# A change to a kernel

A Trainium2 kernel in raw Bass. Each change is traced through the code before it is run; then its result is given, and at the end why.

## The inputs

From the reference program:

~~~python
D_MODEL = 1024
BATCH = 1
SEQ = 512
DEPTH = 2
CHUNK = 64
Q_BLOCK = 128
RMS_EPS = 1e-6
ROPE_THETA = 500000.0
MLA_ROPE_THETA = 10000.0
MACARON_WEIGHT = 0.5
N_MOD = 9
D_FF = 2816
FOX_HEADS = 8
FOX_HD = 64
FOX_GATE_BIAS = 3.0
DSA_HEADS = 8
DSA_HD = 64
DSA_ROT = DSA_HD // 4
IDX_HEADS = 4
IDX_HD = 64
IDX_ROT = IDX_HD // 4
DSA_TOPK_MAX = 256
MLA_HEADS = 8
MLA_NOPE = 128
MLA_ROPE = 64
MLA_V = 128
MLA_Q_LORA = 384
MLA_KV_LORA = 256
MLA_DOWN = MLA_Q_LORA + MLA_KV_LORA + MLA_ROPE
HYB_SIZES = (FOX_HEADS * FOX_HD, FOX_HEADS * FOX_HD, FOX_HEADS * FOX_HD, FOX_HEADS,
             DSA_HEADS * DSA_HD, DSA_HEADS * DSA_HD, DSA_HEADS * DSA_HD,
             IDX_HEADS * IDX_HD, IDX_HEADS, IDX_HD)
HYB_IN = sum(HYB_SIZES)
HYB_OUT = FOX_HEADS * FOX_HD + DSA_HEADS * DSA_HD
N_EVEN = (DEPTH + 1) // 2
N_ODD = DEPTH // 2
D_FF_2 = 4 * D_MODEL
EPS = 1e-6
NEG_BIG = -1e30
M_HEADS = 4
M_DIM = D_MODEL // 16
M_WIDTH = M_HEADS * M_DIM
M_CONV = 4
M_CHUNK = 128
def setup_inputs(seed=0):
    out = dict(first_inputs(seed))
    for name, value in second_inputs(seed + 1).items():
        if name != "x":
            out[name + "_2"] = value
    return out
def setup_inputs(seed=0):
    import zlib
    import numpy as np
    out = dict(_drawn_inputs(seed))
    spreads = {}
    factors = {'norm_g': 5.083,
     'fox_b_f': 3.504,
     'mla_q_norm': 8.0,
     'mla_kv_norm': 8.0,
     'mlstm_norm_g_2': 8.0,
     'diff_q_norm_g_2': 7.515,
     'diff_k_norm_g_2': 7.57,
     'diff_subln_g_2': 4.37,
     'hgrn_lb_param_2': 3.283,
     'hgrn_norm_g_2': 8.0}
    for name, (base, spread) in spreads.items():
        noise = np.random.default_rng([zlib.crc32(name.encode()), seed]).standard_normal(out[name].shape)
        drawn = base * np.exp(spread * noise) if base else spread * noise
        out[name] = __import__('jax').numpy.asarray(drawn.astype(out[name].dtype))
    for name, factor in factors.items():
        out[name] = (out[name] * factor).astype(out[name].dtype)
    return out
~~~

## The kernel

This version passes the check below. Parts that the changes do not touch are left out, as marked.

~~~python
import math
from contextlib import ExitStack
import numpy as np
import concourse.bass as bass
from concourse import mybir
F32 = mybir.dt.float32
F32R = mybir.dt.float32r
I32 = mybir.dt.int32
U32 = mybir.dt.uint32
ALU = mybir.AluOpType
ACT = mybir.ActivationFunctionType
AX = mybir.AxisListType
P = 128
T = 512
NB = T // P
# ... lines 16 to 27 left out
FOX_H = 8
DSA_H = 8
# ... lines 30 to 32 left out
RING = 4
# ... lines 34 to 38 left out
N_ADA = DEPTH * N_MOD * D // 256
# ... lines 40 to 89 left out
class Place:
    def __init__(self, eng, sems):
        self.eng, self.sems = eng, sems
        self.slab = self.group = self.ada = 0
# ... lines 94 to 96 left out
        self.rope = self.unit = self.prob = self.head = self.duo = self.slot = 0
# ... lines 98 to 103 left out
    def passed(self, name, n=1):
        self.seen[name] = self.seen.get(name, 0) + n
    def groups_taken(self):
        if self.group:
            self.eng.wait_ge(self.sems("lin_taken0"), (self.group + 1) // 2)
        if self.group > 1:
            self.eng.wait_ge(self.sems("lin_taken1"), self.group // 2)
    def chunk_final(self, c, per):
        g = self.group - DC // per + c // per
        if self.group:
            self.eng.wait_ge(self.sems(f"lin_taken{g % 2}"), g // 2 + 1)
class Fresh:
    def __init__(self, high, first, late=0, gates=None):
        self.high, self.first, self.late, self.gates = high, first, late, gates
def at(value, it, per):
    return value if isinstance(it, int) else it * per + value
HYB_ORDER = (8, 9, 4, 5, 6, 7, 0, 1, 2, 3)
IN_ORDER = (3, 4, 5, 6, 8, 7, 0, 1, 9, 2)
# ... lines 122 to 127 stand in the diff
    with ExitStack() as ctx:
        sems = {}
        def s(name):
            if name not in sems:
                sems[name] = ctx.enter_context(nc.semaphore(name))
            return sems[name]
        place = {}
        def sb(name, shape, dt=F32):
            place[name] = -(-place.get("end", nc.sbuf_base) // 32) * 32
# ... lines 137 to 143 left out
        big = sb("big", [P, 32, T])
        wk = sb("wk", [P, 6, T])
        tabs = sb("tabs", [P, 4, T])
        ring = sb("ring", [P, RING, SLAB])
        S = sb("S", [P, 2, T])
        E = sb("E", [P, 4, T])
# ... lines 150 to 159 left out
        rt = sb("rt", [P, T])
        rstd = sb("rstd", [P, T])
        sq = sb("sq", [P, 2, T])
        st = sb("st", [P, 64])
        stat = sb("stat", [P, 4, 4])
# ... lines 165 to 178 left out
        tmpf = tmp[:, :, :].rearrange("p a b -> p (a b)")
# ... lines 180 to 185 left out
        LP = [ctx.enter_context(nc.psum_tensor(f"LP{i}", [P, 2, T], F32)) for i in range(2)]
        XBS = ctx.enter_context(nc.psum_tensor("XB", [P, 4, T], F32))
        XB = [XBS[:, i, :] for i in range(4)]
# ... lines 189 to 219 left out
        def latent_squares(c):
            return Z[:, c, :] if c < 4 else tmpf[:, 1024:1536]
        AD = tmp[:, :, :].rearrange("p a (b t) -> p (a b) t", t=T)
        OD = [tabs[:, 0:3, :].rearrange("p a b -> p (a b)").rearrange("p (j t) -> p j t", j=2),
              wk[:, 0:3, :].rearrange("p a b -> p (a b)").rearrange("p (j t) -> p j t", j=2)]
        def cc(name, a=0, n=None):
            t, (o, wd) = (cst, COFF[name]) if name in COFF else (cst2, COFF2[name])
            return t[:, o + a:o + (wd if n is None else a + n)]
        rt4 = st[:, 54:58]
        R = tabs[:, 3, :]
        mean4, first4 = st[:, 0:4], st[:, 8:12]
        def square_home(c, late, second=False):
            if second:
                return tabs[:, 2 + c % 2, :] if c else rt[:, :]
            return sq[:, c % 2, :] if c else rstd[:, :] if late else sqa
        def square_bank(c):
            return XB[2 + c % 2][:, :] if 0 < c < DC - 2 else square_home(c, False)
        def root4(b=0, n=1):
            return st[:, 58 + b:58 + b + n]
        def cum_tile(hh):
            return u[:, hh, :] if hh >= 4 else (rt[:, :], rstd[:, :], tabs[:, 0, :], tabs[:, 1, :])[hh]
        def hyb_row(i):
            return (sq[0:8, 0, :], sq[0:8, 1, :], rt[0:8, :])[i]
        gate_logs = XB[0][0:8, :]
# ... lines 244 to 249 stand in the diff
        def ones_row(rows, n=T):
            return cc("ones", 0, 1)[rows, :].to_broadcast([rows.stop - rows.start, n])
# ... lines 252 to 261 left out
        mv = [vals(MV + 2 * i, 256) for i in range(3)] + [tmpf[:, 0:1024].rearrange("p (t c) -> p t c", c=256)]
# ... lines 263 to 305 left out
        def beside(pl, name):
            n, _, ada = WIDTH[name]
            return min(ada, N_ADA - (UP0 + 1) - pl.ada) if ada else 0
        def ada_batch(pl):
            first, end = pl.cols, UP0 + pl.ada + (UP0 + 1 + pl.ada == N_ADA)
# ... lines 311 to 316 left out
        SLAB_ORDER = {"hyb": HYB_ORDER, "in0": IN_ORDER, "in1": IN_ORDER}
# ... lines 318 to 329 left out
        def _(sp):
            pl = Place(sp, s)
            def load_ada(a, it):
# ... lines 333 to 337 left out
                src = w["ada"][a] if isinstance(it, int) else w["ada"][it * RING + a]
                sp.dma_start(ada_in[:, a % 2, :], src).then_inc(s(f"ada_in{a % 2}"), 16)
# ... lines 340 to 362 left out
            for name, n, width, _, _ in ORDER:
# ... lines 364 to 371 left out
                def load(k, it):
                    slab = pl.slab + k
                    if slab >= RING:
                        sp.wait_ge(s("lin_done"), at(slab - RING + 1, it, RING))
                        src = w[name][SLAB_ORDER[name][k] if name in SLAB_ORDER else k] if isinstance(it, int) \
# ... lines 377 to 392 left out
        def _(pe):
# ... lines 394 to 402 left out
            def linear(name, kind, src, after=None, fresh=None, amid=None):
# ... lines 404 to 411 left out
                def body(k, it):
                    slab, group = pl.slab + k, pl.group + k
# ... lines 414 to 514 left out
            def mixed(name):
                ready = set()
                def src(c):
# ... lines 518 to 522 left out
            def input_of(high):
                def src(c):
# ... lines 525 to 537 left out
            def hidden_src(n, per=1):
                first, high, low = pl.low, big_r[:, 0:n, :], big_r[:, n:2 * n, :]
                pl.low += n // per
                used = set()
                def src(c):
# ... lines 543 to 547 left out
            def ffn(up, down):
                src, fresh = norm(u_hi1, up == "gu00")
# ... lines 550 to 553 left out
            def rotate(chunks, weights):
                for i, c in enumerate(chunks):
                    if pl.rope + i >= 2:
                        pe.wait_ge(s("rope_done"), pl.rope + i - 1)
                    mm(XB[1 + (pl.rope + i) % 2][:, :], weights, big[:, c, :]).then_inc(s("rot_done"), 1)
                pl.rope += len(chunks)
            def diff_attention(l, score, val, beside):
                n_units = DIFF_H * NB
                u0, p0, h0 = 2 * l * n_units, pl.prob, pl.head
                for n in range(n_units + 3):
                    if n < n_units:
                        hh, qb = divmod(n, NB)
# ... lines 566 to 580 left out
                    if n >= 3:
                        i = n - 3
                        hh, qb = divmod(i, NB)
                        if qb == 0 and h0 + hh >= 2:
                            pe.wait_ge(s("o_taken"), h0 + hh - 1)
# ... lines 586 to 592 left out
            def attention(heads, score, val, hd):
                per = P // hd
                n_units = heads * NB
                pe.wait_ge(s("rope_done"), pl.rope)
                u0, p0, h0 = pl.unit, pl.prob, pl.head
                for n in range(n_units + 3):
                    if n < n_units:
                        hh, qb = divmod(n, NB)
# ... lines 601 to 603 left out
                        score(hh, qb, XB[k % 2]).then_inc(s("scores_done"), 1)
# ... lines 605 to 613 left out
                    if n >= 3:
                        i = n - 3
                        hh, qb = divmod(i, NB)
# ... lines 617 to 651 left out
            src, fresh = norm(u_hi1)
            def index_products(first):
                pe.wait_ge(s("rope_done"), 3)
                pe.wait_ge(s("iw_taken"), 1)
                pe.wait_ge(s("cum_ready"), 1)
                for n in range(first, first + 2):
                    qb, i = n // IDX_H + 1, n % IDX_H
                    if n >= 2:
                        pe.wait_ge(s("idx_used"), n - 1)
                    mm(idx_bank(n), big[half(i), IQ + i // 2, blk(qb)],
                       big[half(i), IK, 0:(qb + 1) * P]).then_inc(s("idx_done"), 1)
# ... lines 663 to 669 stand in the diff
                    mm(bank[:, :], cc("ident")[0:8, first + i:first + i + 1].to_broadcast([8, P]),
# ... lines 671 to 690 stand in the diff
                    mm(banks[j][:, 0:W], big[half(j), FQ + g, blk(qb)], big[half(j), FK + g, 0:W], stop=False)
                for j in range(2):
                    mm(banks[j][:, d], cc("ident"), masks[:, P:2 * P], start=False)\
                        .then_inc(s("duo_scores"), 1)
            def dsa_scores(g, qb, banks):
                W = (qb + 1) * P
                for j in range(2):
                    mm(banks[j][:, 0:W], big[half(j), DQ + g, blk(qb)], big[half(j), DK + g, 0:W])\
                        .then_inc(s("duo_scores"), 1)
            def duo_attention(pairs, scores, val, beside=None):
                n_steps = pairs * NB
                for n in range(n_steps + 3):
                    if n < n_steps:
                        k = pl.duo + n
                        if k >= 2:
                            pe.wait_ge(s("duo_max"), 2 * (k - 1))
                        scores(n // NB, n % NB, XB[2 * (k % 2):2 * (k % 2) + 2])
                        if beside:
                            beside(n)
                    if 0 <= n - 2 < n_steps:
                        k, qb = pl.duo + n - 2, (n - 2) % NB
                        if k >= 1:
                            pe.wait_ge(s("duo_pt"), k)
                        pe.wait_ge(s("duo_probs"), 2 * (k + 1))
                        for j in range(2):
                            for b in range(qb + 1):
                                last = pe.transpose(LP[1][:, j, blk(b)], E[:, 2 * (k % 2) + j, blk(b)], cc("ident"))
                        last.then_inc(s("duo_transposed"), 1)
                    if n >= 3:
                        k, (g, qb) = pl.duo + n - 3, divmod(n - 3, NB)
                        if qb == 0 and pl.head + g >= 2:
                            pe.wait_ge(s("o_taken"), pl.head + g - 1)
                        pe.wait_ge(s("duo_pt"), k + 1)
                        pt = sq if k % 2 else ET
                        for b in range(qb + 1):
                            for j in range(2):
                                last = mm(LP[0][half(j), (pl.head + g) % 2, blk(qb)], val(2 * g + j, b),
                                          pt[:, j, blk(b)], start=b == 0, stop=b == qb)
                        last.then_inc(s("pv_duo"), 1)
                pl.duo += n_steps
                pl.head += pairs
            pe.wait_ge(s("rope_done"), pl.rope)
            pe.wait_ge(s("idx_used"), 3 * IDX_H)
            pe.wait_ge(s("cum_taken"), 4)
            pl.got("masks_ready")
            FOX_G = FOX_H // 2
            def duo_scores(g, qb, banks):
                if g < FOX_G:
                    fox_scores(g, qb, banks)
                else:
                    dsa_scores(g - FOX_G, qb, banks)
            def duo_values(hh, b):
                v, i = (fv, hh) if hh < FOX_H else (dv, hh - FOX_H)
                return v[:, b, 64 * i:64 * i + 64]
            def gates_beside(n):
                if n == 0:
                    pl.groups_taken()
                if n < 4:
                    spread_gates(4 + n, [LP[0][:, 1, :]])
            duo_attention((FOX_H + DSA_H) // 2, duo_scores, duo_values, gates_beside)
            pe.wait_ge(s("o_taken"), pl.head)
            linear("hybo", "fm", mixed("hybo"))
            pl.wo = True
            ffn("gu01", "dn01")
            ffn("gu10", "dn10")
            src, fresh = norm(u_hi1)
            first = pl.group
            def slab_taken(k):
                g = first + k
                pe.wait_ge(s(f"lin_taken{g % 2}"), g // 2 + 1)
# ... lines 761 to 811 left out
            for l in range(DEPTH):
                src, fresh = late_norm(twice=l == 0, gates=l)
                first = pl.group - 1
                def slab_taken(k):
                    g = first + k
                    pe.wait_ge(s(f"lin_taken{g % 2}"), g // 2 + 1)
# ... lines 818 to 955 left out
                def weighted(n):
# ... lines 957 to 959 left out
                    for j in range(2):
                        hh = 2 * cp + j
# ... lines 962 to 1004 left out
                src = mixed(f"wo{l}")
                def out_products(k, chunks):
                    slab, group = pl.slab + k, pl.group + k
# ... lines 1008 to 1052 left out
                src, fresh = late_norm()
# ... lines 1054 to 1057 left out
        def _(act):
            pl = Place(act, s)
            def f(o, i, fn, **kw):
                return act.activation(o, i, fn, **kw)
            def high(q, it=0):
                slab, width = CUT_SLABS[q]
# ... lines 1064 to 1068 left out
            def high_quarter(q, i):
                slab, width = CUT_SLABS[q]
# ... lines 1071 to 1124 left out
            def late_rms(gains, per=1, cut_at=(7,), twice=False):
# ... lines 1126 to 1140 left out
                if twice:
                    pl.got("second_mean")
                    f(mean4, mean4, ACT.Sqrt, bias=cc("eps")).then_inc(s("second_root"), 1)
            def hrms(per=1, cut_at=(7,)):
                if pl.norm:
                    act.wait_ge(s("total_ready"), pl.seen.get("total_ready", 0))
                for c in range(DC):
# ... lines 1148 to 1153 left out
                    if c >= 3:
                        act.wait_ge(s("sq_added"), pl.seen.get("sq_added", 0) + c - 2)
# ... lines 1156 to 1163 left out
                f(rt4, XB[1][:, 0:NB], ACT.Sqrt, scale=1.0 / D, bias=cc("eps")).then_inc(s("rt_ready"), 1)
                pl.norm += 1
            def ffn(l, j, up, down, per=1):
# ... lines 1167 to 1171 left out
                for part in "ab":
                    g0, s0 = pl.group, pl.slab
                    def silu(k, it):
                        act.wait_ge(s("lin_done"), at(s0 + k + 1, it, RING))
# ... lines 1176 to 1179 left out
                    if up + part == "gu11a":
                        pl.got("second_raw")
                        f(st[:, 22:26], st[:, 18:22], ACT.Exp).then_inc(s("second_exp"), 1)
                        pl.got("second_raw")
                        f(st[:, 46:50], st[:, 42:46], ACT.Exp).then_inc(s("second_exp"), 1)
                    layer(down + part, last=part == "b",
                          behind=final_chunk if down + part == "dn11b" else angles if up + part == "gu00a" else None)
            def angles(k):
                for i in range(4) if k == DC - 1 else ():
                    pl.got("ang_ready")
                    f(tabs[:, i, :], big[:, ANGLES[i], :], ACT.Sin).then_inc(s("tab_ready"), 1)
            def diff_attention(l, beside):
                n_units = DIFF_H * NB
                u0, p0 = 2 * l * n_units, pl.prob
                for n in range(n_units + 2):
                    if n < n_units:
# ... lines 1196 to 1198 left out
                        for m in range(2):
                            k = 2 * n + m
                            act.wait_ge(s("diff_max"), u0 + k + 1)
                            f(E[:, k % 4, 0:W], S[:, m, 0:W], ACT.Exp, scale=-1.0, bias=stat[:, k % 4, 0:1],
                              accum_out=stat[:, k % 4, 1:2]).then_inc(s("diff_exp"), 1)
                    if n >= 2:
# ... lines 1205 to 1208 left out
                        f(ET[:, i % 2, 0:W], XB[3][:, 0:W], ACT.Copy).then_inc(s("pt_done"), 1)
                    beside(n)
                pl.prob += n_units
            def attention(heads, scale, hd, beside):
                n_units = heads * NB
                u0, p0 = pl.unit, pl.prob
                for n in range(n_units + 2):
                    if n < n_units:
# ... lines 1217 to 1220 left out
                        f(E[:, (p0 + n) % 4, 0:W], S[:, k % 2, 0:W], ACT.Exp, scale=scale, bias=stat[:, k % 4, 0:1],
                          accum_out=stat[:, k % 4, 1:2]).then_inc(s("exp_done"), 1)
                    if n >= 2:
# ... lines 1224 to 1228 left out
                        f(ET[:, k % 2, 0:W], XB[2 + k % 2][:, 0:W], ACT.Copy).then_inc(s("pt_done"), 1)
                    beside(n)
                pl.unit += n_units
                pl.prob += n_units
# ... lines 1233 to 1249 stand in the diff
                        if k >= 2:
# ... lines 1251 to 1256 stand in the diff
            act.wait_ge(s("small_in"), 16)
            f(csil[:, :], sp_("cond", 0, DC), ACT.Silu).then_inc(s("cond_ready"), 1)
            act.wait_ge(s("early_in"), 16)
# ... lines 1260 to 1263 left out
            high_input(u_hi1, (3 * 1) * DC)
            def index_relus(first):
# ... lines 1266 to 1279 stand in the diff
                for i, bank in enumerate(banks):
# ... lines 1281 to 1288 stand in the diff
            layer("hybv", values_beside, last=True)
            def cut_output(name, c):
                pl.got("o_taken")
                high_mixed(name, c)
            def behind_heads(n):
                if n % NB == 3 and n >= 7 and n < 32:
                    cut_output("hybo", n // NB - 1)
                if n in (20, 21, 22, 24):
                    high_quarter(pl.cut, (20, 21, 22, 24).index(n))
                if n in (25, 26, 28, 29):
                    high_quarter(pl.cut + 1, (25, 26, 28, 29).index(n))
            duo_attention((FOX_H + DSA_H) // 2, lambda n: take_gates(4 + n, [LP[0][:, 1, :]]) if n < 4 else None,
                          behind_heads)
            cut_output("hybo", 7)
            layer("hybo", last=True)
            ffn(0, 2, "gu01", "dn01", 2)
            ffn(1, 0, "gu10", "dn10")
# ... lines 1306 to 1308 left out
            first = pl.group
            def latent_square(k, it):
                act.wait_ge(s("lin_done"), pl.slab + k + 1)
# ... lines 1312 to 1315 left out
                f(o, LP[(first + k) % 2][:, 0:n, :], ACT.Square).then_inc(s("latent_squared"), 1)
            def round_latents(k):
                act.wait_ge(s(f"lin_taken{(first + k) % 2}"), (first + k) // 2 + 1)
                for c in ((0, 1), (2, 3), (4,))[k]:
                    f(latent_high(c), big[:, c, :], ACT.Copy).then_inc(s("latent_high"), 1)
# ... lines 1321 to 1342 left out
            for l in range(DEPTH):
                late_rms(sp_("norm1", l * DC, DC) if l else gain, cut_at=(7,) if l else (6,), twice=l == 0)
                first = pl.group - 1
                def slab_taken(k):
                    g = first + k
                    act.wait_ge(s(f"lin_taken{g % 2}"), g // 2 + 1)
                def squares_of(k, it):
                    k += 1
                    if 1 <= k < 5:
                        act.wait_ge(s("lin_done"), pl.slab + k)
                        c = 22 + 2 * ((k - 1) % 2)
                        f(big[:, c:c + 2, :], LP[(first + k) % 2][:, :, :], ACT.Square).then_inc(s("qk_squared"), 1)
                    if k == 1:
                        f(gate_rest(0), XB[2][64:68, :], ACT.Copy)
                        f(gate_rest(1), XB[2][96:100, :], ACT.Copy).then_inc(s("gates_moved"), 1)
# ... lines 1358 to 1361 left out
                def level_exp(step):
                    pl.got("x_ready")
                    z = Z[:, 2 * (step % 2):2 * (step % 2) + 2, :]
                    f(z, z, ACT.Exp).then_inc(s("ex_ready"), 1)
# ... lines 1366 to 1370 left out
                def behind_slab(k):
                    if k == 2:
                        qk_root(0)
                    if k == 4:
                        pl.got("gate_abs")
                        f(gate_row(4), gate_row(4), ACT.Exp, scale=-1.0).then_inc(s("scalar_chain"), 1)
                        pl.got("scalar_chain")
                        f(gate_row(4), gate_row(4), ACT.Ln, bias=1.0).then_inc(s("gate_ln"), 1)
                        qk_root(1)
                    if k == 5:
                        slab_taken(k)
                        f(big[:, SP:SP + 2, :], big[:, HF:HF + 2, :], ACT.Sigmoid, scale=-1.0).then_inc(s("scalar_chain"), 1)
# ... lines 1383 to 1413 left out
                def memory_exp(n):
# ... lines 1415 to 1418 left out
                    for j in range(2):
                        hh = 2 * cp + j
                        f(E[:, 2 * (n % 2) + j, 0:T - b * P], Z[:, hh, b * P:T], ACT.Exp,
                          bias=tokw[:, 4 * b + hh:4 * b + hh + 1]).then_inc(s("me_done"), 1)
# ... lines 1423 to 1479 left out
        def _(gp):
            pl = Place(gp, s)
            def rest(q, it=0):
                slab, width = CUT_SLABS[q]
# ... lines 1484 to 1504 left out
            def low_hidden(n, per):
                g0, first = pl.group, pl.low
                pl.low += n // per
                def take(k, it):
                    p = (g0 + k) % 2
                    gp.wait_ge(s("h_high"), at(first + k + 1, it, RING))
# ... lines 1511 to 1513 left out
                    src = tmp[:, p, (2 - per) * T:2 * T].rearrange("p (a b) -> p a b", a=per)
# ... lines 1515 to 1517 left out
            def late_square(c, twice):
                gp.wait_ge(s("h_squared"), pl.seen.get("h_squared", 0) + c + 1)
                o = square_home(0, True)
                gp.tensor_tensor(o, o, square_home(c, True), ALU.add).then_inc(s("sq_added"), 1)
                pl.got("sq_added")
                if twice:
                    gp.wait_ge(s("seconds"), c + 1)
                    o = square_home(0, True, True)
                    gp.tensor_tensor(o, o, square_home(c, True, True), ALU.add).then_inc(s("second_added"), 1)
                    pl.got("second_added")
            def late_squares(cut_at=(7,), twice=False):
                for c in range(DC - 2 if twice else 1, DC):
                    if c == DC - 1:
                        gp.nop().then_inc(s("squares_summed"), 1)
                        if twice:
                            gp.nop().then_inc(s("seconds_summed"), 1)
# ... lines 1534 to 1542 left out
            def squares(cut_at=(7,)):
                h0 = pl.seen.get("h_squared", 0)
                for c in range(1, DC):
                    if c == DC - 1:
                        gp.nop().then_inc(s("squares_summed"), 1)
# ... lines 1548 to 1552 left out
                    gp.wait_ge(s("h_squared"), h0 + c + 1)
                    gp.tensor_tensor(sqa, sqa, sq[:, c % 2, :], ALU.add).then_inc(s("sq_added"), 1)
# ... lines 1555 to 1572 left out
                    late_square(k, True)
            def turn(chunks, t, home=S):
                for i, c in enumerate(chunks):
                    k = pl.rope + i
                    if k >= 2:
                        gp.wait_ge(s("rope_done"), k - 1)
                    gp.wait_ge(s("rot_done"), k + 1)
                    gp.tensor_tensor(home[:, k % 2, :], big[:, c, :], t, ALU.mult).then_inc(s("rope_cos"), 1)
                pl.rope += len(chunks)
# ... lines 1582 to 1593 stand in the diff
            ffn("gu01", "dn01", weights_only)
            ffn("gu10", "dn10")
            first_input()
            def latent_rests(k):
                for c in ((0, 1), (2, 3), (4,))[k]:
                    pl.got("latent_high")
                    gp.tensor_tensor(big_r[:, c, :], big[:, c, :], latent_high(c).bitcast(F32), ALU.subtract)\
                        .then_inc(s("latent_cut"), 1)
            def key_turn(k):
                if k == 2:
                    turn((KR,), tabs[:, 3, :], wk[:, 2:4, :])
            def query_turns(k):
                if k % 2 == 0:
                    turn((QR + k, QR + k + 1), tabs[:, 3, :], wk[:, 2:4, :])
# ... lines 1608 to 1613 left out
            gp.wait_ge(s("const2_in"), 16 * (1 + 2 * DEPTH))
# ... lines 1615 to 1637 left out
        def _(dve):
# ... lines 1639 to 1703 left out
            def quarter_rest(q, i):
                slab, width = CUT_SLABS[q]
# ... lines 1706 to 1856 left out
            def ffn(l, j, up, down):
# ... lines 1858 to 1864 left out
                def add(k, it, p):
                    at_ = dyn(h, k, it, 1, 1)
                    o, g = h[:, at_, :], gate[:, at_]
                    stt(o, LP[p][:, 0:1, :], g, o, ALU.mult, ALU.add).then_inc(s(f"lin_taken{p}"), 1)
# ... lines 1869 to 1881 left out
            def residual(l, j, name):
                mod_gate(l, j, 1.0)
                def add(k, it, p):
# ... lines 1885 to 1887 left out
                    ins.then_inc(s(f"lin_taken{p}"), 1)
                take(name, add, lambda k: squares_before(k, False))
                pl.wo = True
            def plain(dst0):
                def body(k, it, p):
                    ts(big[:, bass.ds(it * 2 * RING + 2 * k + dst0, 2) if not isinstance(it, int)
                           else slice(dst0 + 2 * k, dst0 + 2 * k + 2), :], LP[p][:, :, :],
                       1.0, None, ALU.mult)\
                        .then_inc(s(f"lin_taken{p}"), 1)
                return body
            def tokens(dsts):
                def body(k, it, p):
                    ts(dsts[k], LPF[p].rearrange("p (t c) -> p t c", c=256), 1.0, None, ALU.mult)\
                        .then_inc(s(f"lin_taken{p}"), 1)
                return body
            def turn(chunks, t, cosines):
                for i, c in enumerate(chunks):
                    k = pl.rope + i
                    sines = XB[1 + k % 2][:, :]
                    dve.wait_ge(s("rot_done"), k + 1)
                    link(tt(sines, t, sines, ALU.mult))
                    dve.wait_ge(s("rope_cos"), k + 1)
                    tt(big[:, c, :], sines, cosines[:, k % 2, :], ALU.add).then_inc(s("rope_done"), 1)
                pl.rope += len(chunks)
                dve.wait_ge(s("rope_done"), pl.rope)
            def diff_attention(l, dst, lam, beside):
# ... lines 1914 to 1945 left out
            def attention(heads, scale, hd, mask, dst, beside):
# ... lines 1947 to 1952 left out
                for n in range(n_units + 3):
                    if n < n_units:
# ... lines 1955 to 1962 left out
                        ts(stat[:, k % 4, 0:1], stat[:, k % 4, 2:3], -scale, None, ALU.mult).then_inc(s("smax_done"), 1)
# ... lines 1964 to 1971 left out
                    if n < n_units:
                        beside(n)
# ... lines 1974 to 1978 left out
            def duo_attention(pairs, bias, dst, beside=None):
                n_steps = pairs * NB
                def out_of(g):
                    dve.wait_ge(s("pv_duo"), pl.duo + (g + 1) * NB)
                    dve.tensor_copy(u[:, dst + g, :], LP[0][:, (pl.head + g) % 2, :]).then_inc(s("o_taken"), 1)
                for n in range(n_steps + 3):
                    if n < n_steps:
                        k, (g, qb) = pl.duo + n, divmod(n, NB)
                        W = (qb + 1) * P
# ... lines 1988 to 1997 stand in the diff
                        k, W = pl.duo + n - 1, ((n - 1) % NB + 1) * P
                        e = 2 * (k % 2)
                        dve.wait_ge(s("duo_exp"), 2 * (k + 1))
                        link(dve.reciprocal(stat[:, e:e + 2, 3:4], stat[:, e:e + 2, 1:2]))
                        for j in range(2):
                            ts(E[:, e + j, 0:W], E[:, e + j, 0:W], stat[:, e + j, 3:4], None, ALU.mult)\
                                .then_inc(s("duo_probs"), 1)
                    if beside and n < n_steps:
                        beside(n)
                    if n >= 3 and (n - 2) % NB == 0:
                        out_of((n - 2) // NB - 1)
                pl.duo += n_steps
                pl.head += pairs
# ... lines 2011 to 2017 left out
            dve.wait_ge(s("ada_summed"), UP0)
            tt(mod[:, 0:2 * UP0], XB[3][:, 0:2 * UP0], modb[:, 0:2 * UP0], ALU.add).then_inc(s("ada_done"), UP0)
# ... lines 2020 to 2025 stand in the diff
                dve.wait_ge(s(f"lin_taken{g % 2}"), g // 2 + 1)
                link(ts(hyb_row(0), big[r8, GT, :], sp_("foxb")[r8, :], None, ALU.add))
                link(ts(hyb_row(1), hyb_row(0), 0.0, None, ALU.min))
                stt(hyb_row(2), hyb_row(0), -1.0, hyb_row(0), ALU.mult, ALU.max).then_inc(s("gate_abs"), 1)
# ... lines 2030 to 2034 left out
            def index_sums(first):
                for n in range(first, first + 2):
                    qb, i = n // IDX_H + 1, n % IDX_H
                    sc = select_tile(qb)
                    dve.wait_ge(s("idx_relu"), n + 1)
                    iwc = tokw[:, 4 * qb + i:4 * qb + i + 1]
                    before = sc if i else cc("chunk", T - (qb + 1) * P, (qb + 1) * P)
                    stt(sc, idx_bank(n), iwc, before, ALU.mult, ALU.add).then_inc(s("idx_used"), 1)
                    dve.wait_ge(s("idx_used"), n + 1)
# ... lines 2044 to 2050 stand in the diff
                    link(dve.match_replace(work, st[:, 0:8], src, LOWEST))
                    return
                thr = st[:, 7:8]
                link(ts(work, sc, thr, 0.0, ALU.is_gt, ALU.add, accum_out=st[:, 8:9]))
                link(ts(st[:, 9:10], st[:, 8:9], -1.0, float(TOPK), ALU.mult, ALU.add))
                link(ts(eq, sc, thr, None, ALU.is_equal))
                link(dve.tensor_tensor_scan(sc, ones_row(slice(0, P), W), eq, 0.0, ALU.mult, ALU.add))
# ... lines 2058 to 2088 stand in the diff
            link(ts(masks[:, 0:P], cc("chunk", T - P, P), -1.0, None, ALU.mult))
            dve.nop().then_inc(s("masks_ready"), 1)
# ... lines 2091 to 2099 stand in the diff
                return cum_tile(hh)[:, 0:W]
            def duo_bias(hh, qb, W):
                if hh < FOX_H:
# ... lines 2103 to 2109 stand in the diff
                    quarter_rest(pl.cut, (22, 23, 24, 26).index(n))
                if n in (27, 28, 30, 31):
                    quarter_rest(pl.cut + 1, (27, 28, 30, 31).index(n))
            duo_attention((FOX_H + DSA_H) // 2, duo_bias, 0, beside=beside_heads)
# ... lines 2114 to 2119 left out
            def latents(k, it, p):
# ... lines 2121 to 2125 left out
                ins.then_inc(s(f"lin_taken{p}"), 1)
# ... lines 2127 to 2133 left out
            def scaled(dst0, tile):
                def body(k, it, p):
                    tt(big[:, dst0 + 2 * k:dst0 + 2 * k + 2, :], LP[p][:, :, :],
                       tile.unsqueeze(1).to_broadcast([P, 2, T]), ALU.mult).then_inc(s(f"lin_taken{p}"), 1)
# ... lines 2138 to 2154 left out
            def values_taken(k, it, p):
                tt(mv[k], LPF[p].rearrange("p (t c) -> p t c", c=256),
                   latent_root(1).unsqueeze(2).to_broadcast([P, NB, 256]), ALU.mult).then_inc(s(f"lin_taken{p}"), 1)
# ... lines 2158 to 2172 left out
            for l in range(DEPTH):
# ... lines 2174 to 2234 left out
                def exponents(step):
                    b, p = 1 << (step - 1), 2 * (step % 2)
                    Bv, X = (t.rearrange("p c (j i b) -> p (c j) i b", i=2, b=b)
# ... lines 2238 to 2520 left out
    W = {"ada": np.concatenate([_fm(a["ada_w"][l]) for l in range(DEPTH)])}
# ... lines 2522 to 2574 left out
~~~

## The check

Each version is built for the chip and then run in the instruction-level simulator with its race detector on. The run must end, and the outputs must be finite and agree with the reference within bounds. A version can fail by a data race, a semaphore race, a deadlock, NaN or inf, wrong values, a read of memory that it has not written, or a refusal by the build. The simulator fills memory that was never written with NaN and refuses most reads of bytes that still belong to an earlier tile. The race detector takes semaphore waits and drains, with what follows from them, as order. Queue order serves between TensorE's matmuls and transposes, except in the row-tile case below; on another engine it does not order a compute instruction's write after an earlier compute instruction's read, whatever the distance. It also counts as data races, when nothing orders them, two engines on one PSUM bank and 32-partition quadrant, reads included; two matmuls from different row tiles of one tiling mode into one bank and quadrant; and two Pool instructions in which different Q7 cores both read or both write the same 16 partitions, the cores being counted from each operand's start partition. A wait on an engine's compute instruction covers its earlier compute instructions. Most reads of SBUF or PSUM bytes last written under another tensor's name are refused, padding included.

## Change 1, to the kernel above

~~~diff
--- before.py
+++ after.py
@@ -122,6 +122,8 @@
 GATE_SLAB = 10
 GATE_W = P + 32
 FQ, FK, DQ, DK, IQ, IK, GT, FV, DV = 0, 4, 8, 12, 16, 18, 19, 20, 24
+HYB_TURN = ((IQ, IQ + 1), (IK,), (DQ, DQ + 1), (DQ + 2, DQ + 3), (DK, DK + 1), (DK + 2, DK + 3))
+HYB_TURNS = 11
 CQ, CKV, KR, QN, QR, KN, MV = 0, 3, 5, 6, 14, 18, 26
 XQ, XK, XO, AQ, AK, HQ, HF, HG, GI, GF, XV, AV, HV, SP = 0, 2, 4, 6, 10, 14, 16, 18, 20, 21, 22, 24, 28, 30
 def build(nc, x, small, consts, consts2, pos, adab, w, out):
@@ -244,6 +246,10 @@
         def idx_bank(n):
             return XB[3 * (n % 2)][:, 0:(n // IDX_H + 2) * P]
         masks = wk[:, 4, 0:2 * P]
+        turn_sign = st[:, 14:15]
+        TURNED = [8, 9, 10, 11, 12, 13, 14, 15, 0, 1, 2, 3, 4, 5, 6, 7] + list(range(16, 32))
+        def duo_masked(k):
+            return big[:, 28:30, :] if k % 2 else S
         def select_tile(qb):
             o = (0, 256, 640)[qb - 1]
             return tmpf[:, o:o + (qb + 1) * P]
@@ -663,7 +669,7 @@
             def spread_gates(first, banks):
                 if first == 0:
                     pl.got("cum_ready")
-                    pe.wait_ge(s("rope_done"), pl.rope)
+                    pe.wait_ge(s("rope_done"), HYB_TURNS)
                 for i, bank in enumerate(banks):
                     if first + i >= 2:
                         pe.wait_ge(s("cum_taken"), first + i - (1 if first < 4 else 0))
@@ -671,20 +677,18 @@
                        hyb_row(1)).then_inc(s("cum_spread"), 1)
             def index_and_rope(k):
                 if k == 2:
-                    rotate((IQ, IQ + 1), cc("rot16"))
-                if k == 3:
-                    rotate((IK,), cc("rot16"))
+                    g = pl.group + 1
+                    pe.wait_ge(s(f"lin_taken{g % 2}"), g // 2 + 1)
                     for b in range(NB):
                         last = mm(XB[3][:, 4 * b:4 * b + 4], big[32:36, GT, blk(b)], cc("ident")[32:36, 32:36])
                     last.then_inc(s("iw_raw"), 1)
-                if 4 <= k < 8:
-                    rotate((DQ + 2 * k - 8, DQ + 2 * k - 7), cc("rot16"))
-                if k >= 5:
-                    index_products(2 * (k - 5))
+                if 3 <= k < 9:
+                    index_products(2 * (k - 3))
                 if k >= 8:
                     spread_gates(2 * k - 16, [XB[1], XB[2]])
             linear("hyb", "fm", src, after=index_and_rope, fresh=fresh)
-            linear("hybv", "tm", src, after=lambda k: index_products(10) if k == 0 else None)
+            pl.rope += HYB_TURNS
+            linear("hybv", "tm", src)
             def fox_scores(g, qb, banks):
                 W, d = (qb + 1) * P, slice(qb * P, (qb + 1) * P)
                 for j in range(2):
@@ -1233,17 +1237,6 @@
             def duo_attention(pairs, beside=None, behind=None):
                 n_steps = pairs * NB
                 for n in range(n_steps + 2):
-                    if n < n_steps:
-                        k, W = pl.duo + n, (n % NB + 1) * P
-                        if k >= 2:
-                            act.wait_ge(s("duo_transposed"), k - 1)
-                        for j in range(2):
-                            e = 2 * (k % 2) + j
-                            act.wait_ge(s("duo_max"), 2 * k + j + 1)
-                            f(E[:, e, 0:W], S[:, j, 0:W], ACT.Exp, scale=-1.0, bias=stat[:, e, 0:1],
-                              accum_out=stat[:, e, 1:2]).then_inc(s("duo_exp"), 1)
-                        if beside:
-                            beside(n)
                     if n >= 2:
                         k, W = pl.duo + n - 2, ((n - 2) % NB + 1) * P
                         act.wait_ge(s("duo_transposed"), k + 1)
@@ -1251,6 +1244,15 @@
                             act.wait_ge(s("pv_duo"), k - 1)
                         pt = sq if k % 2 else ET
                         f(pt[:, :, 0:W], LP[1][:, :, 0:W], ACT.Copy).then_inc(s("duo_pt"), 1)
+                    if n < n_steps:
+                        k, W = pl.duo + n, (n % NB + 1) * P
+                        for j in range(2):
+                            e = 2 * (k % 2) + j
+                            act.wait_ge(s("duo_max"), 2 * k + j + 1)
+                            f(E[:, e, 0:W], duo_masked(k)[:, j, 0:W], ACT.Exp, scale=-1.0, bias=stat[:, e, 0:1],
+                              accum_out=stat[:, e, 1:2]).then_inc(s("duo_exp"), 1)
+                        if beside:
+                            beside(n)
                     if behind:
                         behind(n)
                 pl.duo += n_steps
@@ -1266,14 +1268,20 @@
                 for n in range(first, first + 2):
                     act.wait_ge(s("idx_done"), n + 1)
                     f(idx_bank(n), idx_bank(n), ACT.Relu, scale=0.125).then_inc(s("idx_relu"), 1)
+            def hyb_take(k):
+                g, c = pl.group + k, 2 * HYB_ORDER[k]
+                act.wait_ge(s("lin_done"), pl.slab + k + 1)
+                f(big[:, c:c + 2, :], LP[g % 2][:, :, :], ACT.Copy, scale=-0.125 if c in (FK, FK + 2, DK, DK + 2) else 1.0)\
+                    .then_inc(s(f"lin_taken{g % 2}"), 1)
             def gates_and_index(k, it):
-                if k == 3:
+                if k >= 4:
+                    index_relus(2 * (k - 4))
+                hyb_take(k)
+                if k == 2:
                     pl.got("gate_abs")
                     f(hyb_row(2), hyb_row(2), ACT.Exp, scale=-1.0).then_inc(s("scalar_chain"), 1)
                     pl.got("scalar_chain")
                     f(gate_logs, hyb_row(2), ACT.Ln, bias=1.0).then_inc(s("gate_ln"), 1)
-                if k >= 6:
-                    index_relus(2 * (k - 6))
                 if k == 9:
                     take_gates(0, [XB[1], XB[2]])
             def take_gates(first, banks):
@@ -1281,8 +1289,6 @@
                     act.wait_ge(s("cum_spread"), first + i + 1)
                     f(cum_tile(first + i), bank[:, :], ACT.Copy).then_inc(s("cum_taken"), 1)
             def values_beside(k, it):
-                if k < 2:
-                    index_relus(8 + 2 * k)
                 if k == 0:
                     take_gates(2, [XB[1], XB[2]])
             layer("hyb", gates_and_index)
@@ -1582,12 +1588,15 @@
             ffn("gu00", "dn00")
             first_input()
             def rope(k, it):
-                if k == 2:
-                    turn((IQ, IQ + 1), tabs[:, 1, :], big[:, 22:24, :])
-                if k == 3:
-                    turn((IK,), tabs[:, 1, :], big[:, 22:24, :])
-                if 4 <= k < 8:
-                    turn((DQ + 2 * k - 8, DQ + 2 * k - 7), tabs[:, 1, :], big[:, 22:24, :])
+                g = pl.group + k
+                if k < len(HYB_TURN):
+                    gp.wait_ge(s(f"lin_taken{g % 2}"), g // 2 + 1)
+                for c in HYB_TURN[k] if k < len(HYB_TURN) else ():
+                    r = pl.rope
+                    if r >= 2:
+                        gp.wait_ge(s("rope_done"), r - 1)
+                    gp.tensor_tensor(big[:, 22 + r % 2, :], big[:, c, :], tabs[:, 1, :], ALU.mult).then_inc(s("rope_cos"), 1)
+                    pl.rope += 1
             layer("hyb", rope)
             layer("hybv", last=True)
             layer("hybo", last=True)
@@ -1988,10 +1997,10 @@
                         for j in range(2):
                             e = 2 * (k % 2) + j
                             dve.wait_ge(s("duo_scores"), 2 * k + j + 1)
-                            if k:
-                                dve.wait_ge(s("duo_exp"), 2 * (k - 1) + j + 1)
+                            if k >= 2:
+                                dve.wait_ge(s("duo_exp"), 2 * (k - 2) + j + 1)
                             dve.tensor_tensor_reduce(
-                                out=S[:, j, 0:W], in0=XB[e][:, 0:W], in1=bias(2 * g + j, qb, W), scale=1.0,
+                                out=duo_masked(k)[:, j, 0:W], in0=XB[e][:, 0:W], in1=bias(2 * g + j, qb, W), scale=1.0,
                                 scalar=-LOWEST, op0=ALU.add, op1=ALU.min, accum_out=stat[:, e, 0:1])\
                                 .then_inc(s("duo_max"), 1)
                     if 1 <= n <= n_steps:
@@ -2020,6 +2029,8 @@
             ffn(0, 0, "gu00", "dn00")
             dve.wait_ge(s("const_in"), 32)
             pl.got("tab_ready", 4)
+            link(dve.tensor_reduce(turn_sign, cc("rot16"), AX.X, ALU.add))
+            link(ts(tabs[:, 0, :], tabs[:, 0, :], turn_sign, -1.0, ALU.mult, ALU.mult))
             mod_in(0, 1)
             def gates_high():
                 r8, g = slice(0, 8), pl.group + 1
@@ -2044,7 +2055,7 @@
             def select(r):
                 qb, i = 1 + r // (TOPK // 8), r % (TOPK // 8)
                 W, sc = (qb + 1) * P, select_tile(qb)
-                work, eq = tmpf[:, 1152:1152 + W], wk[:, 0, 0:W] if qb == 3 else tmpf[:, 1664:1664 + W]
+                work, eq = tmpf[:, 1152:1152 + W], big[:, 22, 0:W] if qb == 3 else tmpf[:, 1664:1664 + W]
                 src = work if i else sc
                 link(dve.max(st[:, 0:8], src))
                 if i < TOPK // 8 - 1:
@@ -2058,31 +2069,37 @@
                 link(stt(sc, sc, st[:, 9:10], eq, ALU.is_le, ALU.mult))
                 link(tt(sc, sc, work, ALU.add))
                 link(ts(sc, sc, NEG, -NEG, ALU.mult, ALU.add))
+            def turn_hyb(k):
+                g = pl.group + k
+                dve.wait_ge(s(f"lin_taken{g % 2}"), g // 2 + 1)
+                for c in HYB_TURN[k]:
+                    r = pl.rope
+                    sines = XB[1 + r % 2][:, :]
+                    link(dve.stream_shuffle(sines, big[:, c, :], TURNED))
+                    link(tt(sines, tabs[:, 0, :], sines, ALU.mult))
+                    dve.wait_ge(s("rope_cos"), r + 1)
+                    tt(big[:, c, :], sines, big[:, 22 + r % 2, :], ALU.add).then_inc(s("rope_done"), 1)
+                    pl.rope += 1
+                dve.wait_ge(s("rope_done"), pl.rope)
             def hyb_taken(k, it, p):
-                c = 2 * HYB_ORDER[k]
-                ts(big[:, c:c + 2, :], LP[p][:, :, :], -0.125 if c in (FK, FK + 2, DK, DK + 2) else 1.0, None, ALU.mult)\
-                    .then_inc(s(f"lin_taken{p}"), 1)
+                if k == 1:
+                    gates_high()
+                if k < len(HYB_TURN):
+                    turn_hyb(k)
                 if k == 2:
-                    turn((IQ, IQ + 1), tabs[:, 0, :], big[:, 22:24, :])
-                    gates_high()
-                if k == 3:
-                    turn((IK,), tabs[:, 0, :], big[:, 22:24, :])
                     pl.got("iw_raw")
                     ts(tokw[:, :], XB[3][:, 0:16], 0.5, None, ALU.mult).then_inc(s("iw_taken"), 1)
                     pl.got("iw_taken")
                     gates_sum()
-                if 4 <= k < 8:
-                    turn((DQ + 2 * k - 8, DQ + 2 * k - 7), tabs[:, 0, :], big[:, 22:24, :])
-                if k >= 5:
-                    index_sums(2 * (k - 5))
-                for r in {6: range(0, 7), 7: range(7, 13), 8: range(13, 19), 9: range(19, 27)}.get(k, ()):
+                if 3 <= k < 9:
+                    index_sums(2 * (k - 3))
+                for r in {4: range(0, 6), 5: range(6, 12), 6: range(12, 18), 7: range(18, 26), 8: range(26, 31),
+                          9: range(31, 38)}.get(k, ()):
                     select(r)
             value_tokens = tokens([fv[:, :, 0:256], fv[:, :, 256:512], dv[:, :, 0:256], dv[:, :, 256:512]])
             def hybv_taken(k, it, p):
                 value_tokens(k, it, p)
-                if k == 0:
-                    index_sums(10)
-                for r in (range(27, 32), range(32, 38), range(38, 43), ())[k]:
+                for r in (range(38, 44), range(44, 48), (), ())[k]:
                     select(r)
             take("hyb", hyb_taken)
             link(ts(masks[:, P:2 * P], cc("causal", T - P, P), -1.0, None, ALU.mult))
@@ -2091,9 +2108,6 @@
             take("hybv", hybv_taken)
             def chunked(qb, W):
                 return cc("chunk", T - W, W)
-            def select_beside(n):
-                if n < 5:
-                    select(43 + n)
             def gate_tile(hh, qb, W):
                 if qb == 0:
                     dve.wait_ge(s("cum_taken"), hh + 1)
@@ -2103,7 +2117,6 @@
                     return gate_tile(hh, qb, W)
                 return select_tile(qb) if qb else masks[:, 0:P]
             def beside_heads(n):
-                select_beside(n)
                 if n in (16, 17, 18, 21, 25, 29):
                     rest_mixed("hybo", (16, 17, 18, 21, 25, 29).index(n))
                 if n in (22, 23, 24, 26):
~~~

### Trace

1. Hunks in order.
- Constants: `HYB_TURN` lists 2+1+2+2+2+2 = 11 chunks, `HYB_TURNS = 11`.
- Helpers: `turn_sign` in `st[:, 14:15]`, `TURNED` swaps 0-7 with 8-15 in each 32 partitions, `duo_masked` alternates `S` and `big[:, 28:30, :]`.
- TensorE: rotations removed, `iw_raw` product at k=2, index products at k=3..8, none in hybv, `spread_gates` waits for `HYB_TURNS`.
- ScalarE: duo loop reordered, `hyb_take` drains LP and increments `lin_taken`, relus at k=4..9.
- GpSimd: cosine products per chunk into `big[:, 22 + r % 2, :]`.
- VectorE: duo wait at distance 2, sign folded into `tabs[:, 0, :]`, `eq` for qb 3 moved from `wk[:, 0, ...]` to `big[:, 22, 0:W]`, `turn_hyb` with `stream_shuffle`, select steps all inside hyb and hybv.

2. Do the turn chunks match the slabs? `HYB_ORDER = (8, 9, 4, 5, 6, 7, ...)` gives chunks 16-17 (IQ), 18-19 (IK, GT), 8-9 and 10-11 (DQ), 12-13 and 14-15 (DK). These are the entries of `HYB_TURN`, so `rope_done` ends at 11, the value that `spread_gates` waits for. `index_products` still waits for 3, which is IQ and IK.

3. Is the sign right? The removed product computed `rot16.T @ x`. Rotate-half needs -x[m+8] for m below 8, so rows 0-7 of the stationary operand hold +1 and rows 8-15 hold -1. The row sum is the opposite of the wanted output sign, and `turn_sign, -1.0, ALU.mult, ALU.mult` negates it. Unrotated rows sum to 0, which also silences the shuffle in quadrants 1 and 3. The contents of `rot16` are not printed; this reading assumes the usual half rotation. The shuffle writes fp32 into PSUM, a 4-byte write with one SBUF input, which the PSUM page allows for VectorE.

4. Is `lin_taken` sound with ScalarE as incrementer? hyb group g is drained after `act.wait_ge(s("lin_done"), pl.slab + k + 1)`. TensorE reuses LP two groups later only after the earlier take, so VectorE's earlier increments precede ScalarE's. In hybv, VectorE increments after products that followed ScalarE's takes. Each parity thus has a chain. TensorE's own wait inside `linear` is left out.

5. Can hyb deadlock?
- k=1: ScalarE takes slab 1; VectorE turns IK and runs `gates_high`, raising `gate_abs`.
- k=2: ScalarE takes slab 2, then Exp and Ln; TensorE waits for slab 1's take and makes `iw_raw`; VectorE turns DQ, takes `iw_raw`, runs `gates_sum`.
- k=3: TensorE's `index_products(0)` needs `iw_taken` and `cum_ready`, both from VectorE's k=2. VectorE's `index_sums(0)` needs relus that ScalarE issues at k=4 before `hyb_take(4)`; those need only `idx_done` from k=3.
- k=8: VectorE's `index_sums(10)` needs the relus of ScalarE's k=9, fed by TensorE's k=8 products, which need `idx_used` 9 and 10 from VectorE's k=7. No cycle.

6. Banks: the turns use XB[1], XB[2]; index products use XB[0], XB[3]. `gate_logs` is XB[0], and product 0 waits for `cum_ready`. `iw_raw` is in XB[3], and products wait for `iw_taken`. Gate spreading enters XB[1], XB[2] after 11 turns, which also protects `tabs` 0 and 1 before `cum_tile(2)` and `cum_tile(3)` overwrite them. Closed.

7. GpSimd's r-th product at r >= 2 waits for `rope_done` r-1, meaning turn r-2 has read `big[:, 22 + r % 2, :]`. VectorE waits for `rope_cos` r+1 before reading. Both sides of the pair of buffers are ordered.

8. Duo loop: at k=2, VectorE waits for `duo_exp` 1 and 2, the Exps of step 0 that read S. At k=3 the wait is 3 and 4, guarding chunks 28-29. The removed ScalarE wait `duo_transposed` k-1 now stands first in the iteration as `k + 1` with k = duo+n-2, the same number. Transposes follow `duo_probs`, so E and `stat[:, e, 1:2]` are free when Exp rewrites them. At the last step, k=31, the waits are 59 and 60. PT copies at n feed TensorE at n+1, so there is no cycle. Chunks 28-29 lie above `DV` = 24 plus four chunks.

9. Select schedule. 43 + 5 = 48 old steps means 16 per qb, so TOPK is 128. The new lists hold 6+6+6+8+5+7 = 38, then 6 and 4: steps 0..47 exactly once. qb 1 starts at k=4 after sums 0..3. Step 16 falls at k=6 after sums 6, 7. Step 32 falls at k=9, after sums 10, 11 at k=8. Inputs are ready.

10. Is `big[:, 22, 0:W]` free when `eq` is written? `eq` is reached only when i = 15; for qb 3 that is r = 47, W = 512, a whole chunk. r = 47 lies in `range(44, 48)`, which runs at hybv k=1. In `hybv_taken`, `value_tokens(k, it, p)` comes first. Its targets are `fv[:, :, 0:256]` at k=0 and `fv[:, :, 256:512]` at k=1.

11. Where is `fv`? `FV, DV = 20, 24`. The definition of `vals` and `fv` is left out, but the printed `mv` uses `vals(MV + 2 * i, 256)`: width 256 times four token blocks is two chunks, matching its step of 2. Width 512 times four is four chunks, so `fv` is chunks 20..23 and `DV` starts at 24. Block b=2, `fv[:, 2, :]`, is therefore exactly chunk 22. Both value slabs have already filled it when r = 47 runs `link(ts(eq, sc, thr, None, ALU.is_equal))`, which replaces it with zeros and ones.

12. Does anything refill it? hybv k=2 and k=3 write only `dv`. The duo loop reads `v[:, b, 64 * i:64 * i + 64]` with v = fv for heads 0..7, and every qb >= 2 uses b = 2. So all eight forget-gate heads mix equality flags in place of the values of tokens 256..383, for queries 256..511. The numbers are finite. TensorE's reads follow VectorE's probabilities, hence follow `eq`, so this overwrite is ordered and no race is reported. The bytes belong to the one tensor `big`, so no name refusal arises either.

13. Could the damage fall within bounds? The flags are mostly 0 with scarce ones, unrelated to the values, and a quarter of the keys is affected in half the queries. The result flows through `hybo` into the residual stream.

14. Weighing: synchronisation, banks and counts close on the printed lines. The ordered overwrite of chunk 22 at r = 47 is certain on every schedule, given the layout implied by `FV` and `DV`. The forecast is a completed run with finite outputs that differ from the reference beyond the bounds. The residual doubt is the unprinted `fv` definition.

Verdict before the run: it gives wrong values (chance of passing: 9 in 100).

### Result

The version deadlocked.

~~~text
DeadlockException: Deadlock detected!
simulate(): machine quiescent with 12 timeline(s) still parked — deadlock:
  Core 0: PE waits for DVE, DVE waits for PE.
  The program has branches, so an instruction said to be still to come may never run.
  Core 0: PE is stuck at I-7430 (EventSemaphore, just before kernel.py:402): lin_taken0 (Sem122) is 69 and must be >= 70. DVE I-23155 (TensorTensor, kernel.py:2149) would add 1, but comes 6 instructions after I-23146, where DVE is stuck; 56 more instructions would add to it.
  Core 0: DVE is stuck at I-23146 (TensorTensor, kernel.py:1917): rot_done (Sem160) is 1 and must be >= 12. PE I-7467 (Matmult, kernel.py:402) would add 1, but comes 33 instructions after I-7430, where PE is stuck; 19 more instructions would add to it.
  Core 0: ACT is stuck at I-16353 (Activation, kernel.py:1065): lin_done (Sem118) is 140 and mu
~~~

## Trying a fix

VectorE is parked at kernel.py:1917 with `rot_done` at 1 and 12 wanted. The hyb hunks drop all `rotate` calls there, so eleven `rot_done` increments vanish, yet `pl.rope` advances by `HYB_TURNS` on each side. The first later `turn`, likely that of `KR`, has k = 11 and waits for 12; TensorE has rotated once and then waits for VectorE at `lin_taken0`, 69 against 70. ScalarE's `lin_done` follows; the message is cut there. GpSimd's `turn` makes the same wait. Both must subtract `HYB_TURNS`; bank parity and `rope_done` need `pl.rope` unchanged. The deadlock hid steps 10 to 12: `eq` overwrites `fv`. It needs a chunk free in hybv: `sq[:, 0, :]`, whose rows `hyb_row(0)` already reuses.

~~~diff
--- before.py
+++ after.py
@@ -1583,5 +1583,5 @@
                     if k >= 2:
                         gp.wait_ge(s("rope_done"), k - 1)
-                    gp.wait_ge(s("rot_done"), k + 1)
+                    gp.wait_ge(s("rot_done"), k + 1 - HYB_TURNS)
                     gp.tensor_tensor(home[:, k % 2, :], big[:, c, :], t, ALU.mult).then_inc(s("rope_cos"), 1)
                 pl.rope += len(chunks)
@@ -1914,5 +1914,5 @@
                     k = pl.rope + i
                     sines = XB[1 + k % 2][:, :]
-                    dve.wait_ge(s("rot_done"), k + 1)
+                    dve.wait_ge(s("rot_done"), k + 1 - HYB_TURNS)
                     link(tt(sines, t, sines, ALU.mult))
                     dve.wait_ge(s("rope_cos"), k + 1)
@@ -2056,5 +2056,5 @@
                 qb, i = 1 + r // (TOPK // 8), r % (TOPK // 8)
                 W, sc = (qb + 1) * P, select_tile(qb)
-                work, eq = tmpf[:, 1152:1152 + W], big[:, 22, 0:W] if qb == 3 else tmpf[:, 1664:1664 + W]
+                work, eq = tmpf[:, 1152:1152 + W], sq[:, 0, 0:W] if qb == 3 else tmpf[:, 1664:1664 + W]
                 src = work if i else sc
                 link(dve.max(st[:, 0:8], src))
~~~

The first later turn now waits for `rot_done` 1, which TensorE has given, and each further turn for its own rotation. `eq` in `sq[:, 0, :]` leaves `fv` whole; TensorE spreads only `hyb_row(1)`, and ScalarE refills `sq` after VectorE's probabilities. Risks are an unprinted reader of `hyb_row(0)` or of `sq` during hybv, the unprinted `rot16`, and a race or wrong value past the old stop. Passing is more likely than not. Chance of passing: 77 in 100.

The patched version passed the check.

The run confirms that the two lowered waits cure the deadlock; the turns keep their order and overlap. It does not prove the `eq` move alone, since no run tested `big[:, 22, 0:W]` without the deadlock. That `sq[:, 0, :]` is free during hybv was read from `hyb_row(0)` and rested partly on left-out lines; the run bears the choice out. The patched version was not run on a chip.

## Why change 1 failed

A wait threshold must be reached by increments that do not themselves depend on the end of that wait. Before the change, each chunk that advanced `pl.rope` also had a `rotate` product that raised `rot_done`, so one counter could serve both. `stream_shuffle` has no such product. A chip would hang too, since its engines meet only through semaphores: the next increment of `rot_done` stands behind TensorE's wait for `lin_taken0`, and the increment that this wait needs stands behind VectorE's wait for `rot_done`.

The trace in hindsight. Step 1 recorded "rotations removed", but no step followed `rot_done`. Step 2 checked only `rope_done`, and step 5 looked for a deadlock inside hyb alone. Step 14 then declared that "synchronisation, banks and counts close on the printed lines", which is false: `pl.rope += HYB_TURNS`, both untouched `rot_done` waits and GpSimd's later `turn((KR,), ...)` are printed. Its forecast of a completed run is false for the same reason.

The second fault, steps 10 to 13, stands on recount: r = 47 is `eq` for qb 3, and `big[:, 22, 0:W]` is likely block 2 of `fv`, already filled. The deadlock came before any output could show it, and its wrong values were never compared with the reference. The patched version does not have it, as `eq` is moved to `sq[:, 0, 0:W]`.

To carry over. When a change removes instructions that increment a semaphore but keeps the running counter from which later thresholds are computed, recompute the first later wait on that semaphore on every engine, beyond the phase that was edited.
